# A change to a kernel

A Trainium2 kernel in raw Bass. Each change is traced through the code before it is run; then its result is given, and at the end why.

## The inputs

From the reference program:

~~~python
D_MODEL = 1024
BATCH = 1
SEQ = 256
DEPTH = 1
RET_HEADS = 4
RET_QK_DIM = 128
RET_V_DIM = 256
RET_CHUNK = 128
ROPE_BASE = 10000.0
MOBA_HEADS = 8
MOBA_HEAD_DIM = 128
MOBA_BLOCK = 256
MOBA_TOPK = 3
MOBA_Q_CHUNK = 16
D_FF = 2816
CONV_WIDTH = 3
NORM_EPS = 1e-6
RET_QK = RET_HEADS * RET_QK_DIM
RET_V = RET_HEADS * RET_V_DIM
MOBA_W = MOBA_HEADS * MOBA_HEAD_DIM
IN_SPLITS = (RET_QK, RET_QK, RET_V, RET_V, MOBA_W, MOBA_W, MOBA_W)
D_IN = RET_QK * 2 + RET_V * 2 + MOBA_W * 3
kernel_name = "hybrid_retention_moba_convffn"
_drawn_inputs = setup_inputs
def setup_inputs(seed: int = 0) -> dict:
    key = jax.random.key(seed)
    ks = jax.random.split(key, 18)
    f32 = jnp.float32
    def nrm(k, shape, fan_in):
        return jax.random.normal(k, shape, f32) * (fan_in ** -0.5)
    def gain(k, shape):
        return 1.0 + 0.02 * jax.random.normal(k, shape, f32)
    def small(k, shape):
        return 0.02 * jax.random.normal(k, shape, f32)
    L = DEPTH
    return {
        "x": jax.random.normal(ks[0], (BATCH, SEQ, D_MODEL), f32),
        "attn_norm": gain(ks[1], (L, D_MODEL)),
        "w_in": nrm(ks[2], (L, D_MODEL, D_IN), D_MODEL),
        "ret_norm_gain": gain(ks[3], (L, RET_V)),
        "ret_norm_bias": small(ks[4], (L, RET_V)),
        "moba_q_gain": gain(ks[5], (L, MOBA_HEAD_DIM)),
        "moba_k_gain": gain(ks[6], (L, MOBA_HEAD_DIM)),
        "w_ret_o": nrm(ks[7], (L, RET_V, D_MODEL), RET_V),
        "w_moba_o": nrm(ks[8], (L, MOBA_W, D_MODEL), MOBA_W),
        "w_gate": nrm(ks[9], (L, D_MODEL, 2 * D_MODEL), D_MODEL),
        "b_gate": small(ks[10], (L, 2 * D_MODEL)),
        "w_out": nrm(ks[11], (L, D_MODEL, D_MODEL), D_MODEL),
        "ffn_norm": gain(ks[12], (L, D_MODEL)),
        "w_up": nrm(ks[13], (L, D_MODEL, 2 * D_FF), D_MODEL),
        "conv_w": nrm(ks[14], (L, CONV_WIDTH, 2 * D_FF), CONV_WIDTH),
        "conv_b": small(ks[15], (L, 2 * D_FF)),
        "w_down": nrm(ks[16], (L, D_FF, D_MODEL), D_FF),
    }
def setup_inputs(seed=0):
    import zlib
    import numpy as np
    out = dict(_drawn_inputs(seed))
    spreads = {}
    factors = {'attn_norm': 3.532,
     'ret_norm_gain': 8.0,
     'ret_norm_bias': 8.0,
     'moba_q_gain': 8.0,
     'moba_k_gain': 8.0,
     'b_gate': 8.0,
     'ffn_norm': 12.365,
     'conv_b': 12.013}
    for name, (base, spread) in spreads.items():
        noise = np.random.default_rng([zlib.crc32(name.encode()), seed]).standard_normal(out[name].shape)
        drawn = base * np.exp(spread * noise) if base else spread * noise
        out[name] = __import__('jax').numpy.asarray(drawn.astype(out[name].dtype))
    for name, factor in factors.items():
        out[name] = (out[name] * factor).astype(out[name].dtype)
    return out
~~~

## The kernel

This version passes the check below. Parts that the changes do not touch are left out, as marked.

~~~python
import math
import numpy as np
import concourse.bass as bass
from concourse import mybir
from contextlib import ExitStack
P = 128
SEQ, D = 256, 1024
NT = SEQ // P
KT = D // P
RET_HEADS, RET_QK, RET_V = 4, 128, 256
MOBA_HEADS, HEAD = 8, 128
D_FF = 2816
# ... lines 13 to 21 left out
X_PIECES = ((0, 1), (1, 2), (2, 4), (4, 8))
# ... lines 23 to 25 left out
(Q_R, K_R, V_R0, V_R1, G_R0, G_R1, Q_M0, Q_M1, K_M0, K_M1, V_M0, V_M1,
# ... lines 27 to 42 left out
def hybrid_layer(nc, x, x_chan0, x_chan1, x_chan2, x_chan3, weights, gate_bias_in, cols, ident_in, mask_in, rotary_in, decay_in, out):
# ... lines 44 to 48 left out
    x_view = x.rearrange("(t p) d -> p t d", p=P)
    out_view = out.rearrange("(t p) d -> p t d", p=P)
    with ExitStack() as ctx:
# ... lines 52 to 62 left out
        ss_x = sb("ss_x", [P, 2])
# ... lines 64 to 81 left out
        xs, gain_col = x_head[:, 2 * KT:], x_head[:, 0:KT]
# ... lines 83 to 107 left out
        xg_hi, xg_lo = h_hi, h_lo
        square_out = a_hi[:, 2 * KT:2 * KT + 4, :].rearrange("p k s -> p (k s)")
        square_out2 = a_lo[:, 2 * KT:2 * KT + 4, :].rearrange("p k s -> p (k s)")
# ... lines 111 to 113 left out
        x_t = xs[:, :].rearrange("p (k s) -> p k s", k=KT)
        y_tok = ys[:, :].rearrange("p (t d) -> p t d", t=NT)
# ... lines 116 to 134 left out
        up_planes = [[part.bitcast(u16) for part in parts]
                     for parts in ([y_tok[:, t, 512:1024] for t in range(NT)],
# ... lines 137 to 158 left out
        head_loaded = {(n, q): raw_loaded[n] if q == cuts[-2] else sem(f"head_loaded{n}{q}")
                       for n, cuts in enumerate(HEAD_CUTS) for q in cuts[:-1]}
        x_chan_loaded = [sem(f"x_chan_loaded{c}") for c in range(len(X_PIECES))]
        xg_hi_ready = sem("xg_hi_ready")
        xg_lo_ready = sem("xg_lo_ready")
# ... lines 164 to 172 left out
        x_loaded = [sem(f"x_loaded{t}") for t in range(NT)]
# ... lines 174 to 178 left out
        sums_x = [sem(f"sums_x{t}") for t in range(NT)]
# ... lines 180 to 219 left out
        inv_x2_ready = sem("inv_x2_ready")
        h2_split = sem("h2_split")
        x_planes_ready = sem("x_planes_ready")
        x_was_turned = [sem(f"x_was_turned{g}") for g in range(4)]
        x_joined = sem("x_joined")
        up_summed = sem("up_summed")
        h2_hi_ready = sem("h2_hi_ready")
        pads_ready = sem("pads_ready")
        up_planes_ready = sem("up_planes_ready")
        up_was_turned = [[sem(f"up_was_turned{jj}{t}") for t in range(NT)] for jj in range(2)]
        up_in_ready = sem("up_in_ready")
        up_scaled = sem("up_scaled")
        conv_gate_done = sem("conv_gate_done")
        silu_done = sem("silu_done")
        prod_ready = sem("prod_ready")
        a_hi_ready = sem("a_hi_ready")
        a_split = sem("a_split")
        piece_summed = sem("piece_summed")
        last_columns_added = sem("last_columns_added")
        out_ready = sem("out_ready")
        stored = sem("stored")
        planes_ready = sem("planes_ready")
        heads_turned = [[sem(f"heads_turned{q}{t}") for t in range(NT)] for q in range(4)]
        heads_joined = sem("heads_joined")
        keys_scaled = sem("keys_scaled")
        gate_planes_ready = sem("gate_planes_ready")
        gate_was_turned = [[sem(f"gate_was_turned{q}{t}") for t in range(NT)] for q in range(2)]
        gates_joined = sem("gates_joined")
        ret_planes_ready = sem("ret_planes_ready")
        ret_turned_done = [sem(f"ret_turned_done{t}") for t in range(NT)]
        ret_joined = sem("ret_joined")
        gains_ready = sem("gains_ready")
        dve_step = sem("dve_step")
        pool_step = sem("pool_step")
        def ubank(u):
            return bank[4 + u % 4]
        def wait_unit_read(eng, u):
            eng.wait_ge(unit_read[u % 4], u // 4 + 1)
        def wait_bank_read(eng, b, j):
            eng.wait_ge(bank_read[b % 2], 2 * (b // 2) + j + 1)
        def block_bank(b, j):
            return bank[2 * (b % 2) + j]
        def first_bank(b, t):
            return (bank[6 + t] if b == Q_R else block_bank(b, t))[:, :]
        def w_parts(n, r=None):
            r = n % SLOTS if r is None else r
            moving = not isinstance(n, int) or n // 2 not in CHANNEL_BLOCKS
            first = SHIFT if moving else 0
            return [w_pair[r][:, first + HALF_ELEMS * i:first + HALF_ELEMS * i + HALF_ELEMS] for i in range(2)]
        block = ctx.enter_context(nc.Block())
        @block.sync
        def _(sp):
            def load_quarters(n, q0):
                q1 = q0 + HEAD_CUTS[n][1]
                part = weights[n, 32 * q0:32 * q1, :].rearrange("g (s c) -> (g s) c", c=512 * (q1 - q0))
                sp.dma_start(raw[n][:, 512 * q0:512 * q1], part).then_inc(head_loaded[n, q0], 16)
            def load_x_chan(c, piece):
# ... lines 277 to 284 stand in the diff
            load_quarters(1, 1)
            load_x_chan(2, x_chan2)
            for q in (2, 3):
                for n in (0, 1):
                    load_quarters(n, q)
            load_x_chan(3, x_chan3)
            for q in (0, 2):
                for n in (2, 3):
                    load_quarters(n, q)
                if q == 0:
                    for t in range(NT):
                        sp.dma_start(y_tok[:, t, :], x_view[:, t, :]).then_inc(x_loaded[t], 16)
            sp.dma_start(ident[:, :], ident_in).then_inc(ident_loaded, 16)
            for r in range(SLOTS):
                sp.wait_ge(lo_ready, r + 1)
                sp.dma_start(raw[r][:, :], weights[SLOTS + r]).then_inc(raw_loaded[r], 16)
                if r == 0:
                    sp.dma_start(rotary, rotary_in).then_inc(rotary_loaded, 16)
                if r == SLOTS - 1:
                    sp.dma_start(decay, decay_in).then_inc(tables_loaded, 16)
                    sp.dma_start(mask[:, :], mask_in).then_inc(tables_loaded, 16)
                    sp.dma_start(col[:, :], cols).then_inc(tables_loaded, 16)
            def turn_heads(q):
                for t in range(NT):
                    sp.wait_ge(planes_ready, 2 * q + t + 1)
                    if q == 2:
                        sp.wait_ge(heads_turned[1][0], 16)
                        sp.wait_ge(heads_turned[1][1], 16)
                    sp.dma_start(turned[q][:, t].rearrange("p w h s -> p (w h) s"),
                                 planes[q][:, t].rearrange("p w c -> p (w c)"), transpose=True)\
                        .then_inc(heads_turned[q][t], 16)
            def turn_pairs(g):
                for j in range(2):
                    sp.wait_ge(pair_planes_ready, 2 * g + j + 1)
                    if g:
                        sp.wait_ge(pair_was_turned[0][0], 16)
                    sp.dma_start(pair_turned[g][j].bitcast(u16).rearrange("p (b s) -> p b s", s=P),
                                 pair_planes[g][j].bitcast(u16), transpose=True).then_inc(pair_was_turned[g][j], 16)
            PAIR_TURNS = {2 * GATE_R0 + 7: 0, 2 * RET_O0 + 7: 1}
            def turn_gates(q):
                if q == 0:
                    sp.wait_ge(unit_made, unit("ret_scores", RET_HEADS - 1) + 1)
                else:
                    sp.wait_ge(ret_p_split, RET_HEADS)
                for t in range(NT):
                    sp.wait_ge(gate_planes_ready, 2 * q + t + 1)
                    sp.dma_start(gate_turned[q][:, t].rearrange("p w m s -> p (w m) s"),
                                 gate_planes[q][:, t].rearrange("p w c -> p (w c)"), transpose=True)\
                        .then_inc(gate_was_turned[q][t], 16)
            def turn_ret(t):
                sp.wait_ge(ret_planes_ready, t + 1)
                for c in range(2):
                    sp.dma_start(ret_turned[t][:, 1024 * c:1024 * c + 1024].rearrange("p (b s) -> p b s", s=P),
                                 ret_planes[t][:, 1024 * c:1024 * c + 1024], transpose=True)\
                        .then_inc(ret_turned_done[t], 16)
            def load_gate_bias(i):
                b = GATES[i]
                if i == 1:
                    sp.wait_ge(heads_joined, 8)
                elif i > 1:
                    wait_bank_read(sp, GATES[i - 2], 1)
                row = gate_bias_in[:, 512 * i:512 * i + 512]
                sp.dma_start(gate_bias[b], row.partition_broadcast(P)).then_inc(gate_bias_loaded[i], 16)
            def turn_merged(i):
                sp.wait_ge(merged_planes_ready, i + 1)
                if i == 2:
                    sp.wait_ge(merged_joined, NT)
                sp.dma_start(merged_turned[i % 2].rearrange("p (b s) -> p b s", s=P), merged_planes[i % 2], transpose=True)\
                    .then_inc(merged_was_turned[i], 16)
            TURN_FIRST = 2 * Q_M0 + 9
            BIAS_LOADS = {TURN_FIRST + 5: 0, 2 * GATE_R0 + 6: 1, 2 * RET_O0 + 8: 2, 2 * GATE_M0 + 11: 3}
            MERGED_TURNS, LATE_TURN = 2 * MOBA_O0 + 9, 2 * MOBA_O1 + 7
            def turn_rotated(q):
                for t in range(NT):
                    sp.wait_ge(rot_planes_ready, 2 * q + t + 1)
                    sp.dma_start(rot_turned[q][t].rearrange("p (b s) -> p b s", s=P), rot_planes[q][t], transpose=True)\
                        .then_inc(rot_was_turned[q][t], 16)
            ROT_TURNS = {2 * V_R0 + 6: 0, 2 * V_R0 + 7: 1}
            GATE_TURNS = {2 * G_R0 + 9: 0, 2 * G_R1 + 8: 1}
# ... lines 364 to 404 left out
            for q, (t, c0, c1) in enumerate(OUT_PIECES):
                sp.wait_ge(out_ready, q + 1)
                sp.dma_start(out_view[:, t, c0:c1], y_tok[:, t, c0:c1]).then_inc(stored, 16)
            sp.wait_ge(stored, 16 * len(OUT_PIECES))
        @block.gpsimd
        def _(pool):
# ... lines 411 to 415 left out
            def inv_sqrt(dst, src, factor, width):
                step(nc.gpsimd.tensor_scalar(dst, src, factor, EPS, ALU.mult, ALU.add))
# ... lines 418 to 433 left out
            for t in range(NT):
                pool.wait_ge(sums_x[t], 1)
                inv_sqrt(inv_x[:, t:t + 1], ss_x[:, t:t + 1], 1.0 / D, 1).then_inc(inv_x_ready, 1)
# ... lines 437 to 442 left out
            for q in range(2):
                for t in range(NT):
                    wait_bank_read(pool, G_R0 + q, t)
# ... lines 446 to 450 left out
            def split_ret(t):
                wait_unit_read(pool, unit("ret_out", RET_HEADS - 1))
                nc.gpsimd.tensor_copy(ret_planes[t].rearrange("p (w c) -> p w c", w=2),
                                      y_tok[:, t, :].bitcast(u16).rearrange("p (c w) -> p w c", w=2))\
                    .then_inc(ret_planes_ready, 1)
            split_ret(0)
            for q in range(4):
# ... lines 458 to 462 left out
                if q == 0:
                    pool.wait_ge(tables_loaded, 48)
                    nc.gpsimd.tensor_tensor(col[:, COL_K_GAIN:COL_K_GAIN + 1], col[:, COL_K_GAIN:COL_K_GAIN + 1],
                                            col[:, COL_Q_GAIN:COL_Q_GAIN + 1], ALU.mult).then_inc(gains_ready, 1)
# ... lines 467 to 480 left out
            for (k0, k1), piece in zip(X_PIECES, (x_chan0[:, 2 * KT:2 * KT + SEQ], x_chan1, x_chan2, x_chan3)):
                pool.dma_start(xs[:, SEQ * k0:SEQ * k1], piece).then_inc(x_again, 16)
# ... lines 483 to 496 left out
            for b in range(UP_BLOCKS):
                for t in range(NT):
# ... lines 499 to 501 left out
                    nc.gpsimd.tensor_copy(up_planes[b % 2][t].rearrange("p (w c) -> p w c", w=2),
                                          y_tok[:, t, 0:512].bitcast(u16).rearrange("p (c w) -> p w c", w=2))\
# ... lines 504 to 512 left out
        def _(pe):
# ... lines 514 to 532 left out
            def first_products(k):
                for b in (Q_R, K_R):
                    n, kk = 2 * (k // 4) + b, k % 4
                    hi, lo = (w[:, 512 * kk:512 * kk + 512] for w in w_parts(n))
                    if b == Q_R:
                        pe.wait_ge(xg_hi_ready, k + 1)
                    pe.wait_ge(piece_hi, 2 * k + b + 1)
                    for t in range(NT):
                        mm(first_bank(b, t), xg_hi[:, k, P * t:P * t + P], hi, start=(k == 0), stop=False)
                    if b == Q_R:
                        pe.wait_ge(xg_lo_ready, k + 1)
# ... lines 544 to 549 left out
                    for t in range(NT):
                        ins = mm(first_bank(b, t), xg_hi[:, k, P * t:P * t + P], lo, start=False, stop=(k == KT - 1))
# ... lines 552 to 585 left out
            def transposes(name, j, pieces):
                pe.wait_ge(ident_loaded, 16)
                o = start_unit(name, j)
                for c, piece in enumerate(pieces):
# ... lines 590 to 599 left out
            def tail_ret_scores():
                for h in range(RET_HEADS):
                    if h == 0:
                        wait_bank_read(pe, Q_R, 1)
# ... lines 604 to 654 left out
            token_block(G_R0)
# ... lines 656 to 732 left out
                if t == 1:
                    ins.then_inc(half_used, 1)
                elif h == 1:
                    ins.then_inc(up_summed, 1)
            with pe.Fori(0, UP_BLOCKS // 2) as i:
                for jj in (1, 0):
                    first = 2 * UP0 + (2 if jj else 4)
                    read_first = UP0 - 2 if jj else UP0
                    for t in range(NT):
                        for h in range(2):
                            up_tile(i * 4 + (first + h), (first + h) % SLOTS, jj, i * 2 + (read_first + t + 1), t, h)
            for j in range(DOWN_HALVES):
                n = DOWN_FIRST_HALF + j
                pe.wait_ge(lo_ready, n + 1)
                pe.wait_ge(a_split, j + 1)
                hi, lo = (w.rearrange("p (k n c) -> p k n c", k=2, n=2) for w in w_parts(n))
                last = j == DOWN_HALVES - 1
                if last:
                    for t, first, end in OUT_PIECES:
                        c, c0 = divmod(first, 512)
                        c1 = c0 + end - first
                        alone = end - first < 512
                        if alone:
                            pe.wait_ge(bank_read[0], UP0 + UP_BLOCKS + 1)
                        o = bank[c0 // 256][:, 0:256] if alone else bank[4 + 2 * t + c][:, c0:c1]
                        for kk in range(2):
                            s_hi, s_lo = (a[:, 2 * j + kk, P * t:P * t + P] for a in (a_hi, a_lo))
                            mm(o, s_hi, hi[:, kk, c, c0:c1], start=(alone and kk == 0), stop=False)
                            mm(o, s_hi, lo[:, kk, c, c0:c1], start=False, stop=False)
                            ins = mm(o, s_lo, hi[:, kk, c, c0:c1], start=False, stop=(kk == 1))
                        ins.then_inc(piece_summed, 1)
                    break
                for kk, t in [(kk, t) for kk in range(2) for t in range(NT)]:
                    k = 2 * j + kk
                    s_hi, s_lo = (a[:, k, P * t:P * t + P] for a in (a_hi, a_lo))
                    for c in range(2):
                        mm(bank[4 + 2 * t + c][:, :], s_hi, hi[:, kk, c, :], start=(k == 0), stop=False)
                        mm(bank[4 + 2 * t + c][:, :], s_hi, lo[:, kk, c, :], start=False, stop=False)
                    for c in range(2):
                        ins = mm(bank[4 + 2 * t + c][:, :], s_lo, hi[:, kk, c, :], start=False,
                                 stop=(c == 1 and t == 1 and kk == 1 and j == DOWN_HALVES - 2))
                ins.then_inc(half_used, 1)
        @block.scalar
        def _(act):
            A = nc.scalar.activation
            nc.scalar.preload_act_table(ACT.Square)
            def split(n, r=None, count=None):
                r = n % SLOTS if r is None else r
                act.wait_ge(raw_loaded[r], 16 * (n // SLOTS + 1) if count is None else count)
                if not isinstance(n, int) or n >= SLOTS:
                    act.wait_ge(half_used, n - (SLOTS - 1))
                A(w_parts(n, r)[0], raw[r][:, :], ACT.Copy).then_inc(hi_ready, 1)
            def split_quarter(n, q):
                if (n, q) in head_loaded:
                    act.wait_ge(head_loaded[n, q], 16)
                c = slice(512 * q, 512 * q + 512)
                A(w_parts(n)[0][:, c], raw[n][:, c], ACT.Copy).then_inc(piece_hi, 1)
# ... lines 790 to 798 stand in the diff
                        for t, scratch in enumerate((square_out, square_out2)):
                            act.wait_ge(x_loaded[t], 16)
                            A(scratch, y_tok[:, t, :], ACT.Square, accum_out=ss_x[:, t:t + 1]).then_inc(sums_x[t], 1)
            def attn_values(b):
                g = b - V_M0
                act.wait_ge(half_used, 2 * b + 2)
                ps = block_bank(b, 0)[:, :].rearrange("p (h d) -> p h d", h=4)
                A(v0_parts[g][0][:, :, :], ps, ACT.Identity, scale=inv_x[:, 0:1]).then_inc(v0_hi_ready, 1)
                A(v_m[:, g, 1, :], block_bank(b, 1)[:, :], ACT.Identity, scale=inv_x[:, 1:2]).then_inc(bank_read[b % 2], 1)
            def probs_high(g):
                act.wait_ge(pairs_joined, 2 * g + 2)
                A(p0_parts[g][0], probs_t[:, 4 * g:4 * g + 4, 0:SEQ], ACT.Copy).then_inc(p0_hi_ready, 1)
            def ret_values_high(b):
                for t in range(NT):
                    act.wait_ge(half_used, 2 * b + 2)
                    act.wait_ge(inv_x_ready, t + 1)
                    h = 2 * (b - V_R0)
                    A(v_r[0][:, t, h:h + 2, :], block_bank(b, t)[:, :].rearrange("p (h d) -> p h d", h=2), ACT.Identity,
                      scale=inv_x[:, t:t + 1]).then_inc(v_hi_ready, 1)
            def ret_probs_high():
                for h in range(RET_HEADS):
                    wait_unit_read(act, unit("ret_scores", h))
                    A(ret_p[0][:, h, :], ret_probs[:, h, :], ACT.Copy).then_inc(ret_p_hi_ready, 1)
            def join_words(dst, turned):
                return A(dst.bitcast(u16).rearrange("p h (s w) -> p w h s", w=2), turned, ACT.Copy)
            def rot_join(q):
                act.wait_ge(rot_planes_ready, 2 * q + NT)
                for t in range(NT):
                    act.wait_ge(rot_was_turned[q][t], 16)
                    join_words((kr_t, qr_t)[q][:, :, P * t:P * t + P],
                               rot_turned[q][t].rearrange("p (w h s) -> p w h s", w=2, s=P)).then_inc(rot_joined, 1)
            def scale_keys(g):
                act.wait_ge(gains_ready, 1)
                for t in range(NT):
                    act.wait_ge(heads_joined, 2 * JOIN_ORDER.index(2 + g) + t + 1)
                    part = km_t[:, 4 * g:4 * g + 4, P * t:P * t + P]
                    A(part, part, ACT.Identity, scale=col[:, COL_K_GAIN:COL_K_GAIN + 1]).then_inc(keys_scaled, 1)
            def silu_gates(b):
                act.wait_ge(half_used, 2 * b + 2)
                for t in range(NT):
                    A(gate_tok[b - G_R0][:, t], block_bank(b, t)[:, :], ACT.Silu, scale=inv_x[:, t:t + 1]).then_inc(bank_read[b % 2], 1)
            def square_heads(b):
                act.wait_ge(half_used, 2 * b + 2)
                if b > Q_M0:
                    act.wait_ge(sums_qk, 2 * (b - Q_M0))
                for t in range(NT):
                    for h in range(4):
                        ins = A(discard[:, 4 * t + h, :], block_bank(b, t)[:, HEAD * h:HEAD * h + HEAD], ACT.Square,
                                scale=inv_x[:, t:t + 1],
                                accum_out=ss_qk[:, b - Q_M0, 4 * t + h:4 * t + h + 1])
                    ins.then_inc(sums_qk, 1)
            def sigmoid_gates(b):
                for t in range(NT):
                    wait_bank_read(act, b, t)
                    A(gate_dst[b][:, t], gate_dst[b][:, t], ACT.Sigmoid).then_inc(gates_ready, 1)
            def ret_join():
                for t in range(NT):
                    act.wait_ge(ret_turned_done[t], 32)
                for t in range(NT):
                    join_words(ret_t[:, :, P * t:P * t + P],
                               ret_turned[t].rearrange("p (w k s) -> p w k s", w=2, s=P)).then_inc(ret_joined, 1)
            def ret_scale():
                act.wait_ge(ret_joined, NT)
                for k in range(KT):
                    ins = A(ret_t[:, k, :], ret_t[:, k, :], ACT.Identity,
# ... lines 864 to 867 left out
            def ret_high(g):
                for j in range(2 * g, 2 * g + 2):
                    act.wait_ge(ret_gated, j + 1)
                    A(a_hi[:, 2 * j:2 * j + 2, :], ret_t[:, 2 * j:2 * j + 2, :], ACT.Copy).then_inc(ret_hi_ready, 1)
            def exps(g):
                act.wait_ge(neg_max_ready, g + 1)
                for j in range(4):
                    for c, (lo_c, hi_c) in enumerate(((0, P), (P, P + SEQ))):
                        i = 8 * g + 2 * j + c
                        ins = A(probs[g][:, j, lo_c:hi_c], probs[g][:, j, lo_c:hi_c], ACT.Exp, scale=QK_SCALE,
                                bias=neg_max[:, i:i + 1], accum_out=row_sum[:, i:i + 1])
                ins.then_inc(exp_done, 1)
            def attn_read(*pieces):
                for g, j in pieces:
                    u = unit(f"moba_out{g}", j)
                    if (g, j) == (0, 1):
                        act.wait_ge(unit_made, unit("moba_out1", 1) + 1)
                    k = KT + 4 * g + 2 * j
                    act.wait_ge(unit_made, u + 1)
                    A(a_hi[:, k:k + 2, :], ubank(u)[:, :].rearrange("p (m s) -> p m s", m=2), ACT.Copy)\
                        .then_inc(attn_hi_ready, 1)
            def merged_join(i):
                act.wait_ge(merged_was_turned[i], 16)
                dst = merged[:, :, P * i:P * i + P] if i < 2 else merged_late
                join_words(dst, merged_turned[i % 2].rearrange("p (w k s) -> p w k s", w=2, s=P)).then_inc(merged_joined, 1)
            def merged_first_high():
                act.wait_ge(merged_joined, NT)
                A(m_hi[:, 0:4, :], merged, ACT.Copy).then_inc(merged_hi_ready, 1)
            def merged_late_high(t):
                if t == 0:
                    act.wait_ge(merged_joined, 3)
                    part = merged_late
                else:
                    u = unit("merged_t1", 0)
                    act.wait_ge(unit_made, u + 1)
                    part = ubank(u)[:, :].rearrange("p (k s) -> p k s", k=4)
                A(m_hi[:, 4:8, P * t:P * t + P], part, ACT.Copy).then_inc(merged_hi_ready, 1)
            def h2_high(i):
                wait_bank_read(act, OUT0 + i // 2, i % 2)
                for k in (2 * i, 2 * i + 1):
                    A(h_hi[:, k, :], x_t[:, k, :], ACT.Identity, scale=col[:, COL_GAIN2 + k:COL_GAIN2 + k + 1])\
                        .then_inc(h2_hi_ready, 1)
                if i == 0:
                    wait_unit_read(act, unit("merged_t1", 0))
                A(squares[:, i].rearrange("p (k s) -> p k s", k=2), x_t[:, 2 * i:2 * i + 2, :], ACT.Square)\
                    .then_inc(squares_ready, 1)
            def up_tok_read(b, t):
                if t == 0:
                    act.wait_ge(up_summed, b + 1)
                else:
                    act.wait_ge(half_used, 2 * (UP0 + b) + 2)
                if b:
                    act.wait_ge(up_planes_ready, 2 * (b - 1) + t + 1)
                else:
                    act.wait_ge(inv_x2_ready, 1)
                A(y_tok[:, t, 0:512], block_bank(UP0 + b, t)[:, :], ACT.Identity, scale=inv_x2[:, t:t + 1])\
                    .then_inc(bank_read[b % 2], 1)
            first = {
                V_R0: lambda: ret_values_high(V_R0), V_R1: lambda: ret_values_high(V_R1),
                G_R0: lambda: silu_gates(G_R0), G_R1: lambda: silu_gates(G_R1), Q_M0: lambda: square_heads(Q_M0),
                Q_M1: lambda: square_heads(Q_M1), K_M0: lambda: square_heads(K_M0),
                K_M1: lambda: square_heads(K_M1),
                V_M1: lambda: attn_values(V_M1),
                GATE_R1: lambda: attn_read((0, 0)), RET_O1: lambda: attn_read((0, 1), (1, 0), (1, 1)),
            }
            second = {
                G_R0: ret_probs_high,
                V_M0: lambda: (ret_high(0), ret_high(1)), V_M1: lambda: (scale_keys(1), exps(0)),
                GATE_R0: lambda: (exps(1), sigmoid_gates(GATE_R0)), GATE_M0: lambda: sigmoid_gates(GATE_M0),
                GATE_R1: lambda: sigmoid_gates(GATE_R1),
            }
            for b in range(OUT0):
                first.get(b, lambda: None)()
                split(2 * b + 4)
                second.get(b, lambda: None)()
                split(2 * b + 5)
                if b in (RET_O0, GATE_M0):
                    probs_high(b - RET_O0)
                if b == GATE_M1:
                    sigmoid_gates(GATE_M1)
                    merged_join(0)
                    merged_join(1)
                    merged_first_high()
                if b in (V_R0, V_R1):
                    rot_join(b - V_R0)
                if b == K_M0:
                    ret_join()
                if b == K_M1:
                    ret_scale()
                if b == V_M0:
                    attn_values(V_M0)
                    scale_keys(0)
            merged_join(2)
            merged_late_high(0)
            merged_late_high(1)
            split(2 * UP0)
            split(2 * UP0 + 1)
            h2_high(0)
            h2_high(1)
            split(2 * UP0 + 2)
            h2_high(2)
            h2_high(3)
            split(2 * UP0 + 3)
            up_tok_read(0, 0)
            def up_join(b):
                if b >= 2:
                    act.wait_ge(prod_ready, b - 1)
                for t in range(NT):
                    act.wait_ge(up_was_turned[b % 2][t], 16 * (b // 2 + 1))
                    A(u_in[:, b % 2, :, PAD + P * t:PAD + P * t + P].bitcast(u16).rearrange("p m (s w) -> p w m s", w=2),
                      up_turned[b % 2][t].rearrange("p (w m s) -> p w m s", w=2, m=4), ACT.Copy).then_inc(up_in_ready, 1)
            def up_scale(b):
                act.wait_ge(up_in_ready, 2 * b + 2)
                if b >= 2:
                    act.wait_ge(a_split, b - 1)
                for j in range(2):
                    for m in (2 * j, 2 * j + 1):
                        c = COL_CONV + 16 * b + 4 * m
                        ins = A(conv[:, b % 2, m, :], u_in[:, b % 2, m, PAD:PAD + SEQ], ACT.Identity,
                                scale=col[:, c + 2:c + 3], bias=col[:, c + 3:c + 4])
                    ins.then_inc(up_scaled, 1)
            def up_silu(b):
                act.wait_ge(conv_gate_done, b + 1)
                A(conv[:, b % 2, 0:2, :], conv[:, b % 2, 0:2, :], ACT.Silu).then_inc(silu_done, 1)
            def up_high(b):
                act.wait_ge(prod_ready, b + 1)
                A(a_hi[:, 2 * b:2 * b + 2, :], prod[:, b % 2, :, :], ACT.Copy).then_inc(a_hi_ready, 1)
            nc.scalar.preload_act_table(ACT.Silu)
            for b in range(UP_BLOCKS + 1):
                n = 2 * (UP0 + b) + 4
                split(n)
                if b < UP_BLOCKS:
                    up_tok_read(b, 1)
                split(n + 1)
                if b >= 2:
                    up_high(b - 2)
                if b >= 1:
                    up_join(b - 1)
                    up_scale(b - 1)
                if b + 1 < UP_BLOCKS:
                    up_tok_read(b + 1, 0)
                if b >= 1:
                    up_silu(b - 1)
            up_high(UP_BLOCKS - 1)
            for n in range(DOWN_FIRST_HALF + 6, HALVES):
                split(n)
            act.wait_ge(x_planes_ready, 4)
            for g in range(4):
                act.wait_ge(x_was_turned[g], 16)
                for t in range(NT):
                    A(x_tok[:, t, SEQ * g:SEQ * g + SEQ].bitcast(u16).rearrange("p (k s w) -> p w k s", k=2, w=2),
                      x_turned[g].rearrange("p (w k t s) -> p w k t s", w=2, k=2, t=NT)[:, :, :, t, :], ACT.Copy)\
                        .then_inc(x_joined, 1)
        @block.vector
        def _(dve):
            tt = nc.vector.tensor_tensor
            ts = nc.vector.tensor_scalar
            stt = nc.vector.scalar_tensor_tensor
            done = [0]
            def step(ins):
                done[0] += 1
                ins.then_inc(dve_step, 1)
                dve.wait_ge(dve_step, done[0])
            def split(n, r=None):
                r = n % SLOTS if r is None else r
                dve.wait_ge(hi_ready, n - 3)
                hi, lo = w_parts(n, r)
                tt(lo, raw[r][:, :], hi.bitcast(f32), ALU.subtract).then_inc(lo_ready, 1)
            def split_quarter(n, q):
                dve.wait_ge(piece_hi, 2 * (4 * (n // 2) + q) + n % 2 + 1)
                c = slice(512 * q, 512 * q + 512)
                hi, lo = w_parts(n)
                tt(lo[:, c], raw[n][:, c], hi[:, c].bitcast(f32), ALU.subtract)\
                    .then_inc(piece_lo if q < 3 else lo_ready, 1)
            def xg_low(k):
                dve.wait_ge(xg_hi_ready, k + 1)
                stt(out=xg_lo[:, k, :], in0=x_t[:, k, :], scalar=gain_col[:, k:k + 1], in1=xg_hi[:, k, :].bitcast(f32),
                    op0=ALU.mult, op1=ALU.subtract).then_inc(xg_lo_ready, 1)
# ... lines 1046 to 1051 stand in the diff
                            dve.wait_ge(warm_done, 1)
                        split_quarter(2 * (k // 4) + b, k % 4)
            def rotate(b):
                q, half = (K_R, Q_R).index(b), RET_QK // 2
                dve.wait_ge(half_used, b + 3)
                dve.wait_ge(inv_x_ready, NT)
                dve.wait_ge(rotary_loaded, 16)
                def spread(row):
                    return row.unsqueeze(1).broadcast_to([P, RET_HEADS, row.shape[1]])
                for t in range(NT):
                    ps, dst, sine = (part.rearrange("p (h d) -> p h d", h=RET_HEADS)
                                     for part in (first_bank(b, t), rot_tok[q][:, t], rot_sine[q][:, t]))
                    inv = inv_x[:, t:t + 1]
                    stt(out=dst, in0=ps, scalar=inv, in1=spread(cos_row[:, t]), op0=ALU.mult, op1=ALU.mult)
                    stt(out=sine[:, :, 0:half], in0=ps[:, :, half:RET_QK], scalar=inv, in1=spread(sin_row[:, t, 0:half]),
                        op0=ALU.mult, op1=ALU.mult)
                    stt(out=sine[:, :, half:RET_QK], in0=ps[:, :, 0:half], scalar=inv,
                        in1=spread(sin_row[:, t, half:RET_QK]), op0=ALU.mult, op1=ALU.mult).then_inc(bank_read[b % 2], 1)
                    wait_bank_read(dve, b, t)
                    tt(dst, dst, sine, ALU.add).then_inc(rot_ready, 1)
            def decays():
                dve.wait_ge(tables_loaded, 48)
                for h in range(RET_HEADS):
                    u = unit("ret_scores", h)
                    dve.wait_ge(unit_made, u + 1)
                    tt(ret_probs[:, h, :], ubank(u)[:, 0:3 * P], decay[:, 3 * P * h:3 * P * h + 3 * P], ALU.mult)\
                        .then_inc(unit_read[u % 4], 1)
            def ret_probs_low():
                for h in range(RET_HEADS):
                    dve.wait_ge(ret_p_hi_ready, h + 1)
                    tt(ret_p[1][:, h, :], ret_probs[:, h, :], ret_p[0][:, h, :].bitcast(f32), ALU.subtract)\
                        .then_inc(ret_p_split, 1)
            def ret_values_low(b):
                for t in range(NT):
                    dve.wait_ge(v_hi_ready, 2 * (b - V_R0) + t + 1)
                    h = 2 * (b - V_R0)
                    stt(out=v_r[1][:, t, h:h + 2, :], in0=block_bank(b, t)[:, :].rearrange("p (h d) -> p h d", h=2),
                        scalar=inv_x[:, t:t + 1], in1=v_r[0][:, t, h:h + 2, :].bitcast(f32),
                        op0=ALU.mult, op1=ALU.subtract).then_inc(bank_read[b % 2], 1)
            def group_stats():
                for h in range(RET_HEADS):
                    dve.wait_ge(unit_made, unit("ret_out", h) + 1)
                    for t in range(NT):
                        ins = nc.vector.bn_stats(gn_stats[:, 2 * h + t, :],
                                                 ubank(unit("ret_out", h))[:, RET_V * t:RET_V * t + RET_V])
                step(ins)
                for i in range(8):
                    ins = nc.vector.bn_aggr(gn_mv[:, i, :], gn_stats[:, i, :])
                ins.then_inc(gn_stats_ready, 1)
                dve.wait_ge(gn_stats_ready, 1)
            def group_norm():
                dve.wait_ge(gn_rstd_ready, 1)
                for h in range(RET_HEADS):
                    u = unit("ret_out", h)
                    for t in range(NT):
                        i = 2 * h + t
                        ins = ts(y_tok[:, t, RET_V * h:RET_V * h + RET_V], ubank(u)[:, RET_V * t:RET_V * t + RET_V],
                                 gn_mv[:, i, 0:1], gn_rstd[:, i:i + 1], ALU.subtract, ALU.mult)
                    ins.then_inc(unit_read[u % 4], 1)
            def qk_norm(b):
# ... lines 1112 to 1117 left out
                for t in range(NT):
                    stt(out=qn[:, q % 2, t].rearrange("p (h d) -> p h d", h=4),
                        in0=block_bank(b, t)[:, :].rearrange("p (h d) -> p h d", h=4), scalar=inv_x[:, t:t + 1],
                        in1=inv_qk[:, q, 4 * t:4 * t + 4].unsqueeze(2).broadcast_to([P, 4, HEAD]),
                        op0=ALU.mult, op1=ALU.mult).then_inc(bank_read[b % 2], 1)
# ... lines 1123 to 1140 left out
            def ret_gate(g):
                dve.wait_ge(gates_joined, 4)
                for j in range(2 * g, 2 * g + 2):
                    dve.wait_ge(ret_affine, j + 1)
                    k = slice(2 * j, 2 * j + 2)
                    tt(ret_t[:, k, :], ret_t[:, k, :], g_t[:, k, :], ALU.mult).then_inc(ret_gated, 1)
# ... lines 1147 to 1151 left out
            def masked_max(g):
# ... lines 1153 to 1155 left out
                for j in range(4):
                    u = unit(f"scores{g}", j)
                    dve.wait_ge(unit_made, u + 1)
                    for c, (lo_c, hi_c) in enumerate(((0, P), (P, P + SEQ))):
                        i = 8 * g + 2 * j + c
                        ins = nc.vector.tensor_tensor_reduce(
                            out=probs[g][:, j, lo_c:hi_c], in0=ubank(u)[:, lo_c:hi_c],
                            in1=mask[:, 2 * P - (hi_c - lo_c):2 * P], scale=1.0, scalar=MASKED,
                            op0=ALU.add, op1=ALU.max, accum_out=row_max[:, i:i + 1])
                    ins.then_inc(unit_read[u % 4], 1)
                wait_unit_read(dve, unit(f"scores{g}", 3))
                ts(neg_max[:, 8 * g:8 * g + 8], row_max[:, 8 * g:8 * g + 8], -QK_SCALE, None, ALU.mult)\
                    .then_inc(neg_max_ready, 1)
            def normalise_probs(g):
                dve.wait_ge(exp_done, g + 1)
                step(nc.vector.reciprocal(inv_sum[:, 8 * g:8 * g + 8], row_sum[:, 8 * g:8 * g + 8]))
                for j in range(4):
                    for c, (lo_c, hi_c) in enumerate(((0, P), (P, P + SEQ))):
                        i = 8 * g + 2 * j + c
                        ins = ts(probs[g][:, j, lo_c:hi_c], probs[g][:, j, lo_c:hi_c], inv_sum[:, i:i + 1], None,
                                 ALU.mult)
# ... lines 1177 to 1187 left out
            def attn_values_low(g):
                ps = block_bank(V_M0 + g, 0)[:, :].rearrange("p (h d) -> p h d", h=4)
                dve.wait_ge(v0_hi_ready, g + 1)
                stt(out=v0_parts[g][1], in0=ps, scalar=inv_x[:, 0:1], in1=v0_parts[g][0].bitcast(f32),
                    op0=ALU.mult, op1=ALU.subtract).then_inc(bank_read[g], 1)
# ... lines 1193 to 1203 left out
            def add_gate_bias(b):
# ... lines 1205 to 1210 left out
                for t in range(NT):
                    stt(out=gate_dst[b][:, t], in0=block_bank(b, t)[:, :], scalar=inv_x[:, t:t + 1], in1=gate_bias[b],
                        op0=ALU.mult, op1=ALU.add).then_inc(bank_read[b % 2], 1)
            def gate_ret(b):
# ... lines 1215 to 1217 left out
                for t in range(NT):
                    tt(summed_ret[c][:, t], block_bank(b, t)[:, :], summed_ret[c][:, t], ALU.mult)\
                        .then_inc(bank_read[b % 2], 1)
                wait_bank_read(dve, b, 1)
            def gate_moba(b, t):
# ... lines 1223 to 1228 left out
                tt(summed_moba[:, t], block_bank(b, t)[:, :], summed_moba[:, t], ALU.mult).then_inc(bank_read[b % 2], 1)
# ... lines 1230 to 1241 left out
            def residual(i):
# ... lines 1243 to 1250 left out
                tt(x_t[:, k, :], block_bank(OUT0 + c, j)[:, :].rearrange("p (k s) -> p k s", k=2), x_t[:, k, :], ALU.add)\
                    .then_inc(bank_read[c], 1)
            def h2_low(i):
                for k in (2 * i, 2 * i + 1):
                    dve.wait_ge(h2_hi_ready, k + 1)
                    stt(out=h_lo[:, k, :], in0=x_t[:, k, :], scalar=col[:, COL_GAIN2 + k:COL_GAIN2 + k + 1],
                        in1=h_hi[:, k, :].bitcast(f32), op0=ALU.mult, op1=ALU.subtract).then_inc(h2_split, 1)
# ... lines 1258 to 1262 left out
            def mean_square():
                u = unit("norm_sums", 0)
                dve.wait_ge(unit_made, u + 1)
                ts(inv_x2[:, :], ubank(u)[:, 0:NT], 1.0 / D, EPS, ALU.mult, ALU.add).then_inc(unit_read[u % 4], 1)
            first = {
                K_R: lambda: rotate(K_R), V_R0: lambda: (rotate(Q_R), ret_values_low(V_R0)),
                V_R1: lambda: ret_values_low(V_R1), G_R0: decays, G_R1: group_stats,
# ... lines 1270 to 1277 left out
            second = {
                G_R0: ret_probs_low, G_R1: group_norm,
# ... lines 1280 to 1322 left out
            def up_conv(b):
                jj = b % 2
                for j in range(2):
                    dve.wait_ge(up_scaled, 2 * b + j + 1)
                    for tap in (1, 0):
                        for i in range(2):
                            m = 2 * j + i
                            c = COL_CONV + 16 * b + 4 * m + tap
                            ins = stt(out=conv[:, jj, m, :], in0=u_in[:, jj, m, tap:tap + SEQ],
                                      scalar=col[:, c:c + 1], in1=conv[:, jj, m, :], op0=ALU.mult, op1=ALU.add)
# ... lines 1333 to 1338 left out
                tt(prod[:, jj, :, :], conv[:, jj, 0:2, :], prod[:, jj, :, :], ALU.mult).then_inc(prod_ready, 1)
# ... lines 1340 to 1359 left out
            for q, (t, c0, c1) in enumerate(OUT_PIECES):
                dve.wait_ge(piece_summed, q + 1)
                total = bank[4 + 2 * t + c0 // 512][:, :] if c1 - c0 == 512 else bank[c0 // 256 - 2][:, 0:256]
                tt(y_tok[:, t, c0:c1], total, x_tok[:, t, c0:c1], ALU.add).then_inc(out_ready, 1)
# ... lines 1364 to 1368 left out
def _pack_weights(w_in, w_gate, w_ret_o, w_moba_o, w_out, w_up, w_down):
# ... lines 1370 to 1384 left out
    for n, quarters in enumerate(HEAD_CUTS):
# ... lines 1386 to 1405 left out
def kernel(x, attn_norm, w_in, ret_norm_gain, ret_norm_bias, moba_q_gain, moba_k_gain, w_ret_o, w_moba_o,
# ... lines 1407 to 1414 left out
    arrays = {
        "x": a["x"][0],
        "x_chan0": np.concatenate([_columns(a["attn_norm"][0]), np.zeros((P, KT), np.float32), x_chan[:, 0:SEQ]], 1),
        **{f"x_chan{c}": x_chan[:, SEQ * k0:SEQ * k1] for c, (k0, k1) in enumerate(X_PIECES) if c},
# ... lines 1419 to 1434 left out
~~~

## The check

Each version is built for the chip and then run in the instruction-level simulator with its race detector on. The run must end, and the outputs must be finite and agree with the reference within bounds. A version can fail by a data race, a semaphore race, a deadlock, NaN or inf, wrong values, a read of memory that it has not written, or a refusal by the build. The simulator fills memory that was never written with NaN and refuses most reads of bytes that still belong to an earlier tile. The race detector takes semaphore waits and drains, with what follows from them, as order. Queue order serves between TensorE's matmuls and transposes, except in the row-tile case below; on another engine it does not order a compute instruction's write after an earlier compute instruction's read, whatever the distance. It also counts as data races, when nothing orders them, two engines on one PSUM bank and 32-partition quadrant, reads included; two matmuls from different row tiles of one tiling mode into one bank and quadrant; and two Pool instructions in which different Q7 cores both read or both write the same 16 partitions, the cores being counted from each operand's start partition. A wait on an engine's compute instruction covers its earlier compute instructions. Most reads of SBUF or PSUM bytes last written under another tensor's name are refused, padding included.

## Change 1, to the kernel above

~~~diff
--- before.py
+++ after.py
@@ -277,8 +277,8 @@
                 k0, k1 = X_PIECES[c]
                 a, z = 2 * KT + SEQ * k0 if k0 else 0, 2 * KT + SEQ * k1
                 sp.dma_start(x_head[:, a:z], piece).then_inc(x_chan_loaded[c], 16)
+            load_quarters(0, 0)
             load_x_chan(0, x_chan0)
-            load_quarters(0, 0)
             load_quarters(1, 0)
             load_x_chan(1, x_chan1)
             load_quarters(0, 1)
@@ -790,9 +790,11 @@
             def xg_high(k):
                 A(xg_hi[:, k, :], x_t[:, k, :], ACT.Identity, scale=gain_col[:, k:k + 1]).then_inc(xg_hi_ready, 1)
             for c, (k0, k1) in enumerate(X_PIECES):
-                act.wait_ge(x_chan_loaded[c], 16)
+                if k0:
+                    act.wait_ge(x_chan_loaded[c], 16)
                 for k in range(k0, k1):
-                    xg_high(k)
+                    if k:
+                        xg_high(k)
                     for b in (Q_R, K_R):
                         split_quarter(2 * (k // 4) + b, k % 4)
                     if k == 5:
@@ -1046,6 +1048,8 @@
             for c, (k0, k1) in enumerate(X_PIECES):
                 dve.wait_ge(x_chan_loaded[c], 16)
                 for k in range(k0, k1):
+                    if k == 0:
+                        ts(xg_hi[:, 0, :], x_t[:, 0, :], gain_col[:, 0:1], None, ALU.mult).then_inc(xg_hi_ready, 1)
                     xg_low(k)
                     for b in (Q_R, K_R):
                         if (k, b) == (4, K_R):
~~~

### Trace

1. The diff, hunk by hunk.
 - Sync queue: `load_quarters(0, 0)` now goes before `load_x_chan(0, x_chan0)`. It touches `raw[0]`, `head_loaded[0, 0]`, `x_head` and `x_chan_loaded[0]`.
 - Scalar: the wait on `x_chan_loaded[c]` runs only for k0 > 0, and `xg_high(k)` only for k > 0. It touches `xg_hi`, `x_t`, `gain_col` and `xg_hi_ready`.
 - Vector: at k == 0 a `ts` writes `xg_hi[:, 0, :]` from `x_t[:, 0, :]` and `gain_col[:, 0:1]`, incrementing `xg_hi_ready`.

2. Sync swap. The two loads write different tensors and each has its own semaphore. `split_quarter(0, 0)` still waits on `head_loaded[0, 0]` at 16, provided the pair is in that dictionary, which its comprehension over the cuts supplies for q = 0. No sync wait stands between the two loads, so the swap alone moves only timing.

3. New Vector instruction. Before it stands `dve.wait_ge(x_chan_loaded[c], 16)` with c = 0. That piece writes `x_head[:, 0:2*KT+256]`, which is columns 0 to 271: the gains at 0..7, zeros at 8..15, and x for k = 0 at 16..271. Both inputs are therefore landed. A [P, 1] scalar is a legal operand, and the output has 256 columns like the input. The following `xg_low(0)` waits `xg_hi_ready` >= 1 before reading `xg_hi[:, 0, :]`, so the same-engine read has a semaphore. `xg_hi`'s dtype declaration is left out; the value is the same product that Scalar formed.

4. Counts. Is each increment of `xg_hi_ready` still present? Vector gives 1 for k = 0 and Scalar gives 7 for k = 1..7, total 8. TensorE waits k + 1, reaching 8 at k = 7. `piece_hi` still rises twice per k from Scalar: at k = 0 to 2, at k = 3 to 8, at k = 7 to 16. Vector's k = 0 step needs nothing later from Scalar than those pieces, and Scalar's k = 0 splits need only the head loads. No cycle is visible there.

5. What does Scalar know when it reaches k = 1? Its waits by then are `head_loaded` for the first quarters and then `x_chan_loaded[1]` at 16, since X_PIECES[1] is (1, 2). It then issues `A(xg_hi[:, 1, :], x_t[:, 1, :], ACT.Identity, scale=gain_col[:, 1:2])`. The x part comes from x_chan1: a = 16 + 256 = 272, z = 528, and is covered. The scale is column 1 of `x_head`, since `gain_col` is `x_head[:, 0:KT]`. Those bytes are written only by the x_chan0 load, whose semaphore is `x_chan_loaded[0]`.

6. Does another wait cover that load? The removed wait was Scalar's only printed one on it. Both loads are issued from sync, but the Trainium skill's DMA page (Bandwidth & Descriptors) says completion is not FIFO per issuing engine and that two DMAs through one engine are unordered. `head_loaded` belongs to other DMAs. Scalar does not wait for any Vector or TensorE result at k = 0 or 1 in the printed lines. The read of `gain_col[:, 1:2]` may thus be unordered with the DMA write: likely a data race, even if the bytes arrive first in simulated time.

7. Middle and last trips. At k = 2 and 4 Scalar waits for `x_chan_loaded[2]` and `[3]`, neither of which is x_chan0's own semaphore either. At k = 7 it reads column 7 with the same question open; k = 1 already decides.

8. Can different increments meet `xg_hi_ready` >= 1? Scalar's k = 1 increment is not ordered after Vector's k = 0 increment. If x_chan1 and the weight quarters land while Vector's `ts` is late, Scalar raises the count to 1 first. TensorE's k = 0 wait could then pass before `xg_hi[:, 0, :]` is written. Vector's own wait could likewise be met by Scalar. This is a semaphore race, and brings a possible early read of `xg_hi`.

9. Ranking. Values would likely be right under ordinary timing, and no hang or build fault appears. One ordering fault stands and a second is likely. The Scalar instruction for k = 1 reads `gain_col` when it runs, while its increment of `xg_hi_ready` comes only at completion. The unordered read against x_chan0's write is thus met first, with the semaphore race just behind it. The forecast is a data race on the gain columns of `x_head`.

Verdict before the run: it fails with a data race (chance of passing: 3 in 100).

### Result

The version failed with a semaphore race.

~~~text
SemaphoreRace: Activation (I-2453) increments semaphore 116:xg_hi_ready from 1 to 2 and is not ordered after DVE (I-3143)'s wait for it >= 1, which can be met by DVE (I-3141) (incremented it to 1) and also by this update: on hardware the wait may pass after either.
~~~

## Trying a fix

Step 8 found it: Activation I-2453 is `xg_high(1)`, raising `xg_hi_ready` from 1 to 2; DVE I-3141 is the new `ts`, I-3143 the wait in `xg_low(0)`. Scalar must follow I-3141.

~~~diff
--- before.py
+++ after.py
@@ -794,4 +794,6 @@
                     act.wait_ge(x_chan_loaded[c], 16)
                 for k in range(k0, k1):
+                    if k == 1:
+                        act.wait_ge(xg_hi_ready, 1)
                     if k:
                         xg_high(k)
~~~

Only Vector can supply the first count, so every later increment by Scalar is ordered after the one that the waits for 1 counted. The same wait carries the landing of x_chan0 to Scalar's reads of `gain_col`. The total stays 8, and Vector's `ts` needs only `x_chan_loaded[0]` in the printed lines, so no cycle appears. The dtype of `xg_hi` and the left-out lines remain a small risk. Chance of passing: 91 in 100.

The patched version passed the check.

The run shows that the race is gone, and the fault is cured: the extra wait supplies needed order. Scalar's k = 1 product and splits now wait for Vector's `ts`; the k = 0 splits still do not. A separate semaphore for Vector's block, with Scalar waiting on `x_chan_loaded[0]`, would free Scalar from `ts`. No run tested the sync swap alone, and the patched version was not run on a chip.

## Why change 1 failed

The checker's semaphore rule decides: among increments of one, as here, an increment that a wait did not count must follow that wait or the increments that it counted. Before the change Scalar raised all eight in order.

A chip could be harmed (not run). If Vector's `ts` is late, TensorE may read an unwritten block, and Vector may use `xg_hi` too early. The Trainium skill's VectorE page says the DRAIN does not make a same-engine read-after-write safe.

The trace in hindsight. Step 8 found the reported fault, but step 9 ranked it second: "The unordered read against x_chan0's write is thus met first". That assumed that the read was unordered, which the run's message does not show.

Step 3 also claimed too much when it said "so the same-engine read has a semaphore". Vector's wait protects the read only if no other engine can supply the first increment, and Scalar could. Step 4 left the same gap by adding 1 and 7 to 8: a correct total says nothing about which increment meets which wait. Listing the two producers beside Scalar's waits before k = 1 would have shown it there. Step 6's data race on the gain columns was not reported, and the patched version orders that read too.

To carry over. When one increment in a counted series moves to another engine, check for each wait that every increment which it does not count is ordered after that wait or after the increments that it counts; a right total is not enough. Check also which later reads relied on the wait that moved with it.
